# A change to a kernel

A Trainium2 kernel in raw Bass. Each change is traced through the code before it is run; then its result is given, and at the end why.

## The inputs

From the reference program:

~~~python
D_MODEL = 1024
BATCH = 1
SEQ = 128
DEPTH = 2
DEC_BATCH = 1
DEC_SEQ = 512
PAST_LEN = 128
GRID_W = 64
HEAD_DIM = 64
N_RET_HEADS = 8
N_NA_HEADS = 8
RET_WIDTH = N_RET_HEADS * HEAD_DIM
NA_WIDTH = N_NA_HEADS * HEAD_DIM
MIX_WIDTH = RET_WIDTH + NA_WIDTH
IN_WIDTH = 4 * RET_WIDTH + 3 * NA_WIDTH
D_FF = 2816
CONV_W = 3
CHUNK = 128
NA_KH_MAX = 8
NA_KW = 16
NA_QB = 16
NA_KB = 2 * NA_KW
ATTN_QBLOCK = 128
ROPE_BASE = 10000.0
EPS = 1e-6
NEG_INF = -1e9
kernel_name = "hymba_retention_natten_prefix_dit"
_drawn_inputs = setup_inputs
def setup_inputs(seed: int = 0) -> dict:
    key = jax.random.key(seed)
    ks = jax.random.split(key, 24)
    f32 = jnp.float32
    def nrm(k, shape, scale):
        return scale * jax.random.normal(k, shape, f32)
    decay_base = jnp.log(jnp.power(2.0, 5.0 + jnp.arange(N_RET_HEADS, dtype=f32)) - 1.0)
    return {
        'x_prompt': nrm(ks[0], (BATCH, SEQ, D_MODEL), 1.0),
        'x_sample': nrm(ks[1], (DEC_BATCH, DEC_SEQ, D_MODEL), 1.0),
        'c': nrm(ks[2], (DEC_BATCH, D_MODEL), 1.0),
        'cache_na_k': nrm(ks[3], (DEC_BATCH, DEPTH, PAST_LEN, N_NA_HEADS, HEAD_DIM), 1.0),
        'cache_na_v': nrm(ks[4], (DEC_BATCH, DEPTH, PAST_LEN, N_NA_HEADS, HEAD_DIM), 1.0),
        'state_ret_fwd': nrm(ks[5], (DEC_BATCH, DEPTH, N_RET_HEADS, HEAD_DIM, HEAD_DIM), 0.5),
        'state_ret_bwd': nrm(ks[6], (DEC_BATCH, DEPTH, N_RET_HEADS, HEAD_DIM, HEAD_DIM), 0.5),
        'c_ctx': nrm(ks[7], (D_MODEL,), 1.0),
        'ada_w': nrm(ks[8], (DEPTH, D_MODEL, 6 * D_MODEL), 0.5 * D_MODEL ** -0.5),
        'ada_b': nrm(ks[9], (DEPTH, 6 * D_MODEL), 0.02),
        'g_pre_mix': 1.0 + nrm(ks[10], (DEPTH, D_MODEL), 0.05),
        'g_post_mix': 1.0 + nrm(ks[11], (DEPTH, D_MODEL), 0.05),
        'g_pre_ffn': 1.0 + nrm(ks[12], (DEPTH, D_MODEL), 0.05),
        'g_post_ffn': 1.0 + nrm(ks[13], (DEPTH, D_MODEL), 0.05),
        'w_in': nrm(ks[14], (DEPTH, D_MODEL, IN_WIDTH), D_MODEL ** -0.5),
        'ret_decay_fwd': decay_base + nrm(ks[15], (DEPTH, N_RET_HEADS), 0.1),
        'ret_decay_bwd': decay_base + nrm(ks[16], (DEPTH, N_RET_HEADS), 0.1),
        'na_rpb': nrm(ks[17], (DEPTH, N_NA_HEADS, 2 * NA_KH_MAX - 1, 2 * NA_KW - 1), 0.5),
        'w_out': nrm(ks[18], (DEPTH, MIX_WIDTH, D_MODEL), MIX_WIDTH ** -0.5),
        'w_up': nrm(ks[19], (DEPTH, D_MODEL, 2 * D_FF), D_MODEL ** -0.5),
        'conv_w': nrm(ks[20], (DEPTH, CONV_W, 2 * D_FF), CONV_W ** -0.5),
        'conv_b': nrm(ks[21], (DEPTH, 2 * D_FF), 0.02),
        'w_down': nrm(ks[22], (DEPTH, D_FF, D_MODEL), D_FF ** -0.5),
    }
def setup_inputs(seed=0):
    import zlib
    import numpy as np
    out = dict(_drawn_inputs(seed))
    spreads = {}
    factors = {'state_ret_fwd': 8.0, 'state_ret_bwd': 8.0, 'conv_b': 5.187}
    for name, (base, spread) in spreads.items():
        noise = np.random.default_rng([zlib.crc32(name.encode()), seed]).standard_normal(out[name].shape)
        drawn = base * np.exp(spread * noise) if base else spread * noise
        out[name] = jnp.asarray(drawn.astype(out[name].dtype))
    for name, factor in factors.items():
        out[name] = (out[name] * factor).astype(out[name].dtype)
    return out
~~~

## The kernel

This version passes the check below. Parts that the changes do not touch are left out, as marked.

~~~python
from contextlib import ExitStack
import numpy as np
import concourse.bass as bass
from concourse import mybir
F32 = mybir.dt.float32
F32R = mybir.dt.float32r
ACT = mybir.ActivationFunctionType
ALU = mybir.AluOpType
AX = mybir.AxisListType
P = 128
D = 1024
DEPTH = 2
CTX = 128
# ... lines 14 to 20 stand in the diff
H = 8
HP = H // 2
F = 2816
KD = D // P
KF = F // P
W = 512
NB_IN = 7
W_IN_COL = [0, 1, 2, 3, 6, 5, 4]
B_TOK = 5
# ... lines 30 to 32 left out
SCALE = DH ** -0.5
# ... lines 34 to 39 left out
ADA = 6 * KD
ADA_FIRST = 2 * KD
# ... lines 42 to 49 stand in the diff
ROUNDS = GS // SLOTS
W_OUT0 = G_IN
W_UP0 = W_OUT0 + G_OUT
W_DOWN0 = W_UP0 + G_UP
# ... lines 54 to 61 left out
    return 8 * b + (q if q < 2 else q + 2)
# ... lines 63 to 69 stand in the diff
        n, i = divmod(col, ADA_FIRST // 2)
# ... lines 71 to 74 left out
NPAR = 256
GROUPS = HP + 1
PAIRS = [(g, i) for g in range(GROUPS) for i in range(NQB)]
# ... lines 78 to 80 left out
BIAS_W = 2 * BIAS_Z + 2 * P + 4 * CG * ROWS
# ... lines 82 to 100 left out
def build(nc, t):
    with ExitStack() as ctx:
        def sem(name):
            return ctx.enter_context(nc.semaphore(name))
        def sb(name, shape, dt=F32, stack=ctx):
            return stack.enter_context(nc.sbuf_tensor(name, shape, dt))
# ... lines 107 to 111 left out
        rope = sb("rope", [P, 2, NT - 1, DH])
        dist = sb("dist", [P, 2, P])
        qpos = sb("qpos", [P, 2, P])
# ... lines 115 to 118 left out
        cond_T = sb("cond_T", [P, KD, 2])
        par = sb("par", [P, DEPTH * NPAR])
# ... lines 121 to 133 left out
        rstd = sb("rstd", [P, NT])
# ... lines 135 to 145 left out
        with ExitStack() as s:
# ... lines 147 to 161 left out
            with ExitStack() as s2:
                bias = sb("bias", [P, H, BIAS_W], F32, s2)
# ... lines 164 to 169 left out
                pt = sb("pt", [P, 2, 2, 3 * P], F32, s2)
# ... lines 171 to 177 stand in the diff
        with ExitStack() as s:
            m = sb("m", [P, KF, TOK], F32, s)
            cv = sb("cv", [P, 4, TOK], F32, s)
            gb_ffn = sb("gb_ffn", [P, 2, D], F32, s)
            sq_ffn = sb("sq_ffn", [P, W], F32, s)
            y_ffn = sb("y_ffn", [P, NT, W], F32, s)
        bank = [ctx.enter_context(nc.psum_tensor(f"bank{i}", [P, 512], F32)) for i in range(8)]
        PER, PRIME, LEAD = {}, {}, {}
        def counted(name, per, prime=0, lead=0):
            s_ = sem(name)
            PER[s_], PRIME[s_], LEAD[s_] = per, prime, lead
# ... lines 189 to 194 stand in the diff
        raw_full = [counted(f"raw_full{i}", 16 * ROUNDS, 0, 16 * LEAD_ROUNDS) for i in range(SLOTS)]
# ... lines 196 to 198 left out
        w_used = counted("w_used", GW, 4)
# ... lines 200 to 213 left out
        norm_mod = counted("norm_mod", 2 * NT)
        norm_mod2 = counted("norm_mod2", 2 * NT)
        norm_hi = counted("norm_hi", 2 * NT)
        norm_lo = counted("norm_lo", 2 * NT)
# ... lines 218 to 257 left out
        gates_in = counted("gates_in", 16 * 2)
        y_done = counted("y_done", 4 * (NT - 1))
        y_sq = counted("y_sq", 4 * NT)
        y_copied = counted("y_copied", 2 * NT)
# ... lines 262 to 276 stand in the diff
        block = ctx.enter_context(nc.Block())
        def at(s_, layer, n):
            return layer * PER[s_] + (n + PRIME[s_] + LEAD[s_])
# ... lines 280 to 296 left out
        KQ_BANKS = [(4, 5), (6, 7), (0, 1), (2, 3)]
        NA_S = [(0, 1), (2, 3)]
        NA_T = (4, 5)
        NA_O = (6, 7)
        RET_BANKS = [(6, 7), (4, 5)]
        RET_OUT = [(2, 3), (0, 1)]
        out_bank = [[0, 1, 2, 3, 4], [5, 6, 7, 4, 5]]
        FFN_TP = [(0, 1), (2, 3), (0, 1), (6, 7), (6, 7)]
        def tp_banks(w, tt):
# ... lines 306 to 313 stand in the diff
                    rnd = r if layer is None else sp_.snap(r + (layer * ROUNDS + LEAD_ROUNDS))
                    for s in range(SLOTS):
                        src = t["stream"][s, bass.ds(rnd, 1), :, :].rearrange("o p n -> p (o n)")
                        sp_.wait_ge(raw_free[s], rnd + 1)
                        sp_.dma_start(raw[:, s, :], src).then_inc(raw_full[s], 16)
            stream(None, 0, 1)
            for dst, src in [(ident[:], t["ident"]), (x[:, 0, :], t["xp"]),
                             (x[:, 1:3, :], t["xs"][0:2 * P, :].rearrange("(i p) d -> p i d", p=P))]:
                sp_.dma_start(dst, src).then_inc(x_in, 16)
# ... lines 323 to 329 stand in the diff
                lay = slice(layer, layer + 1)
                for dst, src in [(dec[:, 0, :], t["dec_f"][lay].to_broadcast([P, H])),
                                 (dec[:, 1, :], t["dec_b"][lay].to_broadcast([P, H])),
                                 (st0[:], t["st0"][lay].rearrange("o p n -> p (o n)")),
# ... lines 334 to 340 stand in the diff
                sp_.wait_ge(st_done, at(st_done, layer, 1))
                sp_.dma_start(t["st"][lay].rearrange("o p n -> (o p) n"), stt[:]).then_inc(kv_out, 16)
                sp_.wait_ge(in_copied, at(in_copied, layer, 3 * NT))
                sp_.dma_start(t["nv"][lay].rearrange("o p n -> (o p) n"), vn[:, 0, :]).then_inc(kv_out, 16)
                sp_.dma_start(na_v[layer].rearrange("(i p) n -> p i n", p=P), vn[:]).then_inc(v_saved, 16)
# ... lines 346 to 404 left out
        def tile_done(b, tt, layer):
            if tt < NT - 1:
                return in_done, at(in_done, layer, (NT - 1) * b + tt + 1)
            return w_used, at(w_used, layer, 4 * b + 4)
# ... lines 409 to 426 stand in the diff
            return slice(tt * P, (tt + 1) * P)
        def gain(k, w, c):
# ... lines 429 to 435 stand in the diff
            return ap.rearrange("p (r g c) -> p g r c", g=NG, c=CG)
        def query_order(ap):
            return ap.rearrange("p (r j c) -> p j r c", j=NQB, c=CB)
        def tap(i, c, j, layer):
            return par[:, bass.ds(2 * j + (layer * NPAR + C_TAP + (i * 2 + c % 2) * KF + c // 2), 1)]
        @block.scalar
        def _(act):
# ... lines 443 to 447 left out
            def split_hi(g, layer):
                s, n = stream_of(g), width(g)
                act.wait_ge(*full(s, layer))
                act.wait_ge(w_used, at(w_used, layer, g - 3))
                act.activation(w_hi[:, g % 4, 0:n], raw[:, s % 4, 0:n], ACT.Copy).then_inc(hi_done, 1)
# ... lines 453 to 459 left out
            def scaled(w, tt, layer):
# ... lines 461 to 464 left out
                act.activation(xn[:, i % 2, :], x[:, tt, :], ACT.Copy, scale=rstd[:, tt:tt + 1]).then_inc(norm_x, 1)
            def modulate(w, tt, layer):
                i = NT * w + tt
                act.wait_ge(norm_tp, at(norm_tp, layer, i + 1))
                if layer or i >= 2:
# ... lines 470 to 476 stand in the diff
                i_.then_inc(norm_mod2, 1)
            def high(w, tt, layer):
                i = NT * w + tt
                act.wait_ge(norm_mod, at(norm_mod, layer, i + 1))
                act.wait_ge(norm_mod2, at(norm_mod2, layer, i + 1))
                act.activation(aT_hi[:, :, toks(tt)], tf[:, i % 2], ACT.Copy).then_inc(norm_hi, 1)
# ... lines 483 to 493 left out
            def qk_evac(b, layer):
                dst, scale = (kT, 1.0) if b else (qT, SCALE)
# ... lines 496 to 501 left out
            def kq_evac(b, a, layer):
                j = HP * (b - B_TOK) + a
                lo, hi = (bank[i] for i in KQ_BANKS[j % 4])
                dst, scale = (kT, 1.0) if b == B_TOK else (qT, SCALE)
                act.wait_ge(w_used, at(w_used, layer, 4 * b + a + 1))
                if b == B_TOK and a == 0:
# ... lines 508 to 514 stand in the diff
                    else:
                        out = dst[:, a, P:TOK].rearrange("p (j r c) -> p j r c", j=NQB, c=CB)[:, :, r0:r1, :]
                        i_ = act.activation(out, query_order(src), ACT.Copy, scale=scale)
                i_.then_inc(kq_T, 1)
            def tile_squares(w, n, tt, layer):
# ... lines 520 to 525 left out
                if n == 1:
                    act.wait_ge(y_base, at(y_base, layer, w + 1))
                    act.activation(std[:, tt:tt + 1], ssq[:, 1, tt:tt + 1], ACT.Sqrt, bias=base[:, tt:tt + 1],
                                   scale=1.0 / D).then_inc(post_std, 1)
            def half_squares(w, n, layer):
                for tt in range(NT):
                    tile_squares(w, n, tt, layer)
# ... lines 533 to 564 stand in the diff
            row_squares(0, 1, 0)
            scaled(0, 0, 0)
# ... lines 567 to 582 stand in the diff
                for b in range(NB_IN):
# ... lines 584 to 594 left out
                    for tt in range(NT):
# ... lines 596 to 598 left out
                        src = bank[in_bank(b, tt)][:]
# ... lines 600 to 666 left out
                with act.Fori(0, KF // 2) as j:
                    def gate_silu(c):
                        act.wait_ge(conv_done, at(conv_done, layer, 4 * j + c + 1))
                        act.activation(cv[:, c, :], cv[:, c, :], ACT.Silu).then_inc(silu_done, 1)
                    for c in range(4):
                        act.wait_ge(w_used, at(w_used, layer, 4 * j + W_UP0 + c + 1))
# ... lines 673 to 679 stand in the diff
# ... lines 680 to 682 left out
# ... lines 683 to 694 stand in the diff
# ... lines 695 to 698 left out
        def _(dve):
            def split_lo(g, layer):
                s, n = stream_of(g), width(g)
                dve.wait_ge(hi_done, at(hi_done, layer, g + 1))
                dve.tensor_tensor(w_lo[:, g % 4, 0:n], raw[:, s % 4, 0:n], w_hi[:, g % 4, 0:n].bitcast(F32),
                                  ALU.subtract).then_inc(raw_free[s % 4], 1)
# ... lines 705 to 709 left out
            def ada(col, layer):
                s = stream_ada(col)
                dve.wait_ge(*full(s, layer))
                n = col - ADA_FIRST if col >= ADA_FIRST else col + ADA - ADA_FIRST
                dve.wait_ge(ada_part, at(ada_part, layer, n))
                ada_products(col, raw[:, s % 4, :], s % 4, 0.0 if col < ADA_FIRST else
                             par[:, layer * NPAR + C_AB + col:layer * NPAR + C_AB + col + 1])
# ... lines 717 to 721 left out
            def row_scale(w, tt, layer):
                i = NT * w + tt
                dve.wait_ge(pre_std, at(pre_std, layer, i + 1))
                dve.reciprocal(rstd[:, tt:tt + 1], std[:, tt:tt + 1]).then_inc(pre_rstd, 1)
            def modulate(w, tt, layer):
# ... lines 727 to 736 stand in the diff
                dve.wait_ge(norm_hi, at(norm_hi, layer, i + 1))
                if layer and w == 0 and tt == 0:
                    dve.wait_ge(w_used, at(w_used, layer - 1, GW))
                dve.tensor_tensor(aT_lo[:, :, toks(tt)], tf[:, i % 2], aT_hi[:, :, toks(tt)].bitcast(F32),
                                  ALU.subtract).then_inc(norm_lo, 1)
            def mod_pre(layer, bias_in_place):
# ... lines 743 to 749 left out
                else:
                    ab = par[:, p + C_AB:p + C_AB + ADA_FIRST].rearrange("p (n e) -> p e n", e=2)
                    m2 = mod[:, 0:ADA_FIRST, :].rearrange("p (n e) c -> p e n c", e=2)
                    half = [P, ADA_FIRST // 2, 2]
# ... lines 754 to 798 left out
            def rotate(b, tts, layer):
                for tt in tts:
                    ps_ = bank[in_bank(b, tt)]
                    dve.wait_ge(*tile_done(b, tt, layer))
                    if b == 1:
                        dve.wait_ge(qk_tp, at(qk_tp, layer, tt + 1))
                    if tt == 0:
                        dve.tensor_copy(tm[:, 0, :], ps_[:]).then_inc(rope_done, 1)
                        continue
                    n = 3 * (4 * b + tt - 1)
                    src = ps_[:].rearrange("p (h g e f) -> p h g e f", h=H, g=2, e=2)
                    swp = t1[:, 1, :].rearrange("p (h g e f) -> p h g e f", h=H, g=2, e=2)
                    sin = rope[:, 1, tt - 1, :].rearrange("p (g e f) -> p g e f", g=2, e=2)
                    if tt > 1:
                        dve.wait_ge(rope_done, at(rope_done, layer, NT * b + tt))
                    dve.tensor_tensor(t1[:, 0, :].rearrange("p (h d) -> p h d", h=H),
                                      ps_[:].rearrange("p (h d) -> p h d", h=H),
                                      rope[:, 0, tt - 1, :].unsqueeze(1).to_broadcast([P, H, DH]),
                                      ALU.mult).then_inc(rope_part, 1)
                    for e_ in range(2):
                        dve.tensor_tensor(swp[:, :, :, e_, :], src[:, :, :, 1 - e_, :],
                                          sin[:, :, e_, :].unsqueeze(1).to_broadcast([P, H, 2, 16]),
                                          ALU.mult).then_inc(rope_part, 1)
                    dve.wait_ge(rope_part, at(rope_part, layer, n + 3))
                    dve.tensor_tensor(tm[:, tt, :], t1[:, 0, :], t1[:, 1, :], ALU.add).then_inc(rope_done, 1)
# ... lines 824 to 877 left out
            def group_norm(layer):
# ... lines 879 to 883 left out
                for i in range(NT):
# ... lines 885 to 890 left out
                    dve.tensor_tensor(x3, x3, gn[:, 3, tt, :].unsqueeze(2).to_broadcast([P, H, DH]),
                                      ALU.mult).then_inc(gn_step, 1)
                    dve.wait_ge(gn_step, at(gn_step, layer, n + 2))
                    dve.tensor_tensor(sg[:, tt, :], vt[:, tt].rearrange("p h d -> p (h d)"), sg[:, tt, :], ALU.mult).then_inc(ret_done, 1)
# ... lines 895 to 949 stand in the diff
            dve.wait_ge(cond_silu, 1)
            for col in range(1, ADA_FIRST, 2):
# ... lines 952 to 955 left out
                if col in (11, 13):
# ... lines 957 to 963 stand in the diff
                if tt + 2 < NT:
                    row_scale(0, tt + 2, 0)
                if tt == 0:
                    split_lo(0, 0)
                low(0, tt, 0)
# ... lines 969 to 974 stand in the diff
                dve.tensor_scalar(lgt[:, 0, :], lg_in, -1.0, None, ALU.mult).then_inc(lg_step, 1)
                dve.wait_ge(lg_step, at(lg_step, layer, 1))
                dve.tensor_tensor(lgt[:, 1, :], lg_in, lgt[:, 0, :], ALU.max).then_inc(lg_step, 1)
# ... lines 978 to 993 stand in the diff
                    if b == 1:
                        rotate(1, range(NT), layer)
# ... lines 996 to 1004 left out
                for tt in range(NT):
                    dve.wait_ge(mix_hi, at(mix_hi, layer, tt + 1))
                    dst = (slice(None), slice(0, HP), slice(tt * P, (tt + 1) * P))
                    dve.tensor_tensor(aT_lo[dst], blk(bank[MIX_BANKS[tt]][:]), aT_hi[dst].bitcast(F32),
                                      ALU.subtract).then_inc(mix_lo, 1)
                for i in range(NPU + 3):
# ... lines 1011 to 1044 left out
                    if i >= 6 and i % 4 == 2:
                        g = (i - 6) // 4
                        dve.wait_ge(mix_hi, at(mix_hi, layer, NT + g + 1))
                        src = bank[NA_O[g % 2]][:]
# ... lines 1049 to 1061 left out
                with dve.Fori(0, KF // 2) as j:
# ... lines 1063 to 1074 stand in the diff
                        dve.tensor_tensor(w_lo[:, c, :], raw[:, c, :], w_hi[:, c, :].bitcast(F32),
                                          ALU.subtract).then_inc(raw_free[c], 1)
                        if c >= 2:
                            s = c - 2
                            dve.wait_ge(silu_done, at(silu_done, layer, 2 * j + s + 1))
                            dve.tensor_tensor(m[:, bass.ds(2 * j + s, 1), :], cv[:, 2 * s:2 * s + 1, :],
# ... lines 1081 to 1094 stand in the diff
                                          ALU.subtract).then_inc(mlo_done, 1)
# ... lines 1096 to 1101 left out
        def _(pe):
# ... lines 1103 to 1106 left out
            def norm_transposes(w, tt, layer):
                i = NT * w + tt
                pe.wait_ge(norm_x, at(norm_x, layer, i + 1))
# ... lines 1110 to 1123 stand in the diff
                i_.then_inc(norm_tp, 1)
# ... lines 1125 to 1176 left out
            def kq_granule(b, a, layer):
# ... lines 1178 to 1181 left out
                elif j < 4:
# ... lines 1183 to 1189 stand in the diff
                        pe.matmul(out, wl, aT_hi[:, k, tok], start=k == 0, stop=False)
                    for out, tok in outs:
# ... lines 1192 to 1326 left out
            def second_half(tt, qs, layer):
# ... lines 1328 to 1333 left out
                for q in qs:
# ... lines 1335 to 1342 left out
                    if tt == NT - 1:
                        i_.then_inc(w_used, 1)
                if tt < NT - 1 and qs[-1] == 3:
# ... lines 1346 to 1352 stand in the diff
                    pe.matmul(out, wh, aT_lo[:, k, tok], start=False, stop=False)
                for out, tok in outs:
# ... lines 1355 to 1360 left out
            norm_transposes(0, 1, 0)
            for tt in range(NT):
# ... lines 1363 to 1369 stand in the diff
                    post = b - 1 in qk_blocks
# ... lines 1371 to 1425 left out
                for tt in range(NT):
                    second_half(tt, (0, 1), layer)
                    if tt >= 2:
                        norm_transposes(1, tt - 2, layer)
# ... lines 1430 to 1440 stand in the diff
                        up_product(c, (1,), k, True)
                with pe.Fori(1, KF // 2) as j:
                    for c in range(4):
                        pe.wait_ge(raw_free[c], at(raw_free[c], layer, j + (S_UP0 // 4 + 1)))
                        pe.wait_ge(conv_done, at(conv_done, layer, 4 * j + c - 3))
                        for k in range(KD):
# ... lines 1447 to 1469 stand in the diff
                                pe.wait_ge(y_copied, at(y_copied, layer, NT * n + (tt + 1)))
# ... lines 1471 to 1477 stand in the diff
                        if n == 1 and tt == 3 and layer + 1 < DEPTH:
                            norm_transposes(0, 0, layer + 1)
# ... lines 1480 to 1499 left out
    rope = np.stack([cos.reshape(LAT, DH), sin.reshape(LAT, DH)])
    rope = rope.reshape(2, NT - 1, P, DH).transpose(2, 0, 1, 3)
    p = np.arange(P)
    dist = np.maximum(np.stack([p[None, :] - p[:, None], p[:, None] - p[None, :]], 1), 0)
    qpos = np.broadcast_to(np.stack([p + 1, P - p])[None], (P, 2, P))
# ... lines 1505 to 1512 left out
def layout(inp):
# ... lines 1514 to 1517 left out
    par = np.zeros((DEPTH, NPAR, P), f)
    lead = np.zeros((ADA_FIRST, P, 1024), f)
    stream = np.zeros((DEPTH, GS, P, 1024), f)
    for l in range(DEPTH):
        par[l] = np.concatenate([np.asarray(inp[n][l]).reshape(-1, P) for n in
                                 ("conv_w", "conv_b", "ada_b", "g_pre_mix", "g_pre_ffn", "g_post_mix", "g_post_ffn")])
        cols = lambda w, c: w[:, c:c + P].reshape(KD, P, P).transpose(1, 0, 2).reshape(P, 1024)
        rows = lambda w, r, n, c: w[r * P:(r + n) * P, c:c + W].reshape(n, P, W).transpose(1, 0, 2).reshape(P, n * W)
# ... lines 1526 to 1532 left out
        for b in range(NB_IN):
            for q in range(4):
                if b >= B_TOK:
                    stream[l, stream_in(b, q)] = cols(inp["w_in"][l], W_IN_COL[b] * W + q * P)
                    continue
                stream[l, stream_in(b, q)] = rows(inp["w_in"][l], 2 * q, 2, W_IN_COL[b] * W)
# ... lines 1539 to 1546 stand in the diff
    a["par"] = par.transpose(2, 0, 1).reshape(P, DEPTH * NPAR)
    a["cond_T"] = a["cond"].reshape(2, KD, P).transpose(2, 1, 0)
# ... lines 1549 to 1578 left out
~~~

## The check

Each version is built for the chip and then run in the instruction-level simulator with its race detector on. The run must end, and the outputs must be finite and agree with the reference within bounds. A version can fail by a data race, a semaphore race, a deadlock, NaN or inf, wrong values, a read of memory that it has not written, or a refusal by the build. The simulator fills memory that was never written with NaN and refuses most reads of bytes that still belong to an earlier tile. The race detector takes semaphore waits and drains, with what follows from them, as order. Queue order serves between TensorE's matmuls and transposes, except in the row-tile case below; on another engine it does not order a compute instruction's write after an earlier compute instruction's read, whatever the distance. It also counts as data races, when nothing orders them, two engines on one PSUM bank and 32-partition quadrant, reads included; two matmuls from different row tiles of one tiling mode into one bank and quadrant; and two Pool instructions in which different Q7 cores both read or both write the same 16 partitions, the cores being counted from each operand's start partition. A wait on an engine's compute instruction covers its earlier compute instructions. Most reads of SBUF or PSUM bytes last written under another tensor's name are refused, padding included.

## Change 1, to the kernel above

~~~diff
--- before.py
+++ after.py
@@ -14,7 +14,8 @@
 LAT = 512
 TOK = CTX + LAT
 NT = TOK // P
-TH = TOK // 2
+TH = 2 * P
+KV = 4
 GRID_W = 64
 ROWS = LAT // GRID_W
 DH = 64
@@ -42,8 +43,11 @@
 G_IN = NB_IN * 4
 G_OUT = 2 * 4
 G_UP = 2 * KF
-DOWN_KT = [(2 * i, 2 * i + 1) for i in range(10)] + [(20,), (21,)]
-G_DOWN = 2 * len(DOWN_KT)
+KT_KEPT = KF - 4
+DOWN_KT = [[(2 * i, 2 * i + 1) for i in range(10)] + [(20,), (21,)],
+           [(20,), (21,), (18, 19)] + [(2 * i, 2 * i + 1) for i in range(9)]]
+G_HALF = len(DOWN_KT[0])
+G_DOWN = 2 * G_HALF
 GW = G_IN + G_OUT + G_UP + G_DOWN
 BIAS_ROUND = 12
 GS = ADA + GW
@@ -63,7 +67,7 @@
 def stream_out(q):
     return S_OUT0 + q + 2 * min(q // 2, 2)
 def stream_down(q):
-    n, i = divmod(q, len(DOWN_KT))
+    n, i = divmod(q, G_HALF)
     return S_DOWN0 + S_HALF * n + (i if i < 4 else 2 * i - 3)
 def stream_ada(col):
     if col < ADA_FIRST:
@@ -171,7 +175,7 @@
         with ExitStack() as s:
             xn = sb("xn", [P, 2, D], F32, s)
             tf = sb("tf", [P, 2, KD, P], F32, s)
-            zt = sb("zt", [P, D], F32, s)
+            zt = sb("zt", [P, W], F32, s)
             sq = sb("sq", [P, D], F32, s)
             y_mix = sb("y_mix", [P, NT, W], F32, s)
             gb_mix = sb("gb_mix", [P, 2, D], F32, s)
@@ -189,6 +193,7 @@
             return s_
         x_in = sem("x_in")
         cond_in = sem("cond_in")
+        gains_in = sem("gains_in")
         const_in = sem("const_in")
         y_out = sem("y_out")
         cond_silu = sem("cond_silu")
@@ -262,15 +267,15 @@
         y_base = counted("y_base", 2)
         post_std = counted("post_std", 2 * NT)
         post_rstd = counted("post_rstd", 2 * NT)
-        post_y = counted("post_y", 4 * NT)
+        post_y = counted("post_y", 2 * NT)
         x_done = counted("x_done", 2 * NT, 2 * NT)
         tap_mid = counted("tap_mid", G_UP)
         tap_left = counted("tap_left", 3 * G_UP)
         conv_done = counted("conv_done", G_UP, 4)
         silu_done = counted("silu_done", KF)
         m_done = counted("m_done", KF, 2)
-        mhi_done = counted("mhi_done", 2 * KF)
-        mlo_done = counted("mlo_done", 2 * KF)
+        mhi_done = counted("mhi_done", KF + KT_KEPT)
+        mlo_done = counted("mlo_done", KF + KT_KEPT)
         primed = sem("primed")
         gates = nc.dram_tensor("gates", [DEPTH, 2, 2, D], F32, kind="Internal").ap()
         na_v = nc.dram_tensor("na_v", [DEPTH, TOK, W], F32, kind="Internal").ap()
@@ -306,8 +311,8 @@
             return FFN_TP[tt] if w else (5 + 2 * tt % 3, 5 + (2 * tt + 1) % 3)
         @block.sync
         def _(sp_):
+            sp_.dma_start(cond_T[:], t["cond_T"]).then_inc(cond_in, 16)
             sp_.dma_start(cond[:].rearrange("p c d -> p (c d)"), t["cond"].to_broadcast([P, 2 * D])).then_inc(cond_in, 16)
-            sp_.dma_start(cond_T[:], t["cond_T"]).then_inc(cond_in, 16)
             sp_.wait_ge(primed, 1)
             def stream(layer, first, last):
                 with sp_.Fori(first, last) as r:
@@ -323,7 +328,9 @@
             stream(None, 1, 2)
             sp_.dma_start(x[:, 3:NT, :], t["xs"][2 * P:LAT, :].rearrange("(i p) d -> p i d", p=P)).then_inc(x_in, 16)
             stream(None, 2, LEAD_ROUNDS)
-            for dst, src in [(par[:], t["par"]), (rope[:], t["rope"]), (dist[:], t["dist"]), (qpos[:], t["qpos"]),
+            sp_.dma_start(par[:], t["par"]).then_inc(gains_in, 16)
+            stream(0, 0, 2)
+            for dst, src in [(rope[:], t["rope"]), (dist[:], t["dist"]), (qpos[:], t["qpos"]),
                              (kpos[:], t["kpos"]), (masks[:], t["masks"])]:
                 sp_.dma_start(dst, src).then_inc(const_in, 16)
             for layer in range(DEPTH):
@@ -334,7 +341,7 @@
                                  (ctx_kT[:], t["ctx_kT"][lay].rearrange("o p n -> p (o n)")),
                                  (ctx_v[:, :, 0:DH], t["ctx_v"][lay].rearrange("o p h d -> (o p) h d"))]:
                     sp_.dma_start(dst, src).then_inc(par_in, 16)
-                stream(layer, 0, BIAS_ROUND)
+                stream(layer, 0 if layer else 2, BIAS_ROUND)
                 for a in range(HP):
                     sp_.dma_start(bias[:, 2 * a:2 * a + 2, :].rearrange("p h k -> p (h k)"),
                                   t["bias"][lay, :, a, :].rearrange("o p n -> (o p) n")).then_inc(bias_in[a], 16)
@@ -409,18 +416,14 @@
         def half_done(w, n, tt, layer):
             if tt < NT - 1:
                 return y_done, at(y_done, layer, (NT - 1) * (2 * w + n) + tt + 1)
-            last = W_DOWN0 + len(DOWN_KT) * (n + 1) if w else W_OUT0 + 4 * (n + 1)
+            last = W_DOWN0 + G_HALF * (n + 1) if w else W_OUT0 + 4 * (n + 1)
             return w_used, at(w_used, layer, last)
-        def kt_free(q, layer):
-            n, kt = divmod(q, KF)
+        def kt_free(n, kt, layer):
             if n == 0 and kt < 4:
                 return at(w_used, layer, W_DOWN0)
-            if kt >= 4:
-                kt -= 4
-            else:
-                n, kt = 0, max(k for k in range(KF) if k % 4 == kt)
-            gi = next(i for i, kts in enumerate(DOWN_KT) if kt in kts)
-            return at(w_used, layer, W_DOWN0 + len(DOWN_KT) * n + gi + 1)
+            before = kt - 4 if kt >= 4 else max(k for k in range(KF) if k % 4 == kt)
+            gi = next(i for i, kts in enumerate(DOWN_KT[n]) if before in kts)
+            return at(w_used, layer, W_DOWN0 + G_HALF * n + gi + 1)
         def x_ready(w, tt, layer):
             return at(x_done, layer, NT * w + tt + 1 - NT)
         def toks(tt):
@@ -429,7 +432,10 @@
             f = 3 * KD * w + k
             return mod[:, KD + f, c:c + 1], mod[:, f, c:c + 1]
         def width(g):
-            return 512 if g >= W_DOWN0 and (g - W_DOWN0) % len(DOWN_KT) >= 10 else 1024
+            if g < W_DOWN0:
+                return 1024
+            n, i = divmod(g - W_DOWN0, G_HALF)
+            return W * len(DOWN_KT[n][i])
         def blk(ap):
             return ap.rearrange("p (a q) -> p a q", a=4)
         def key_order(ap):
@@ -470,7 +476,7 @@
                     act.wait_ge(norm_lo, at(norm_lo, layer, i - 1))
                 if tt == 0:
                     act.wait_ge(mod_done, at(mod_done, layer, MOD_ALL if w else MOD_PRE))
-                for k in range(HP, KD):
+                for k in range(KV, KD):
                     sc, sh = gain(k, w, 1 if tt else 0)
                     i_ = act.activation(tf[:, i % 2, k, :], bank[tp_banks(w, tt)[1]][:, (k - HP) * P:(k - HP + 1) * P],
                                         ACT.Identity, bias=sh, scale=sc)
@@ -508,7 +514,7 @@
                     act.wait_ge(kv_out, at(kv_out, layer, 32))
                     act.wait_ge(v_saved, at(v_saved, layer, 16))
                 act.activation(dst[:, a, 0:P], lo[:, 0:P], ACT.Copy, scale=scale)
-                for r0, r1, src in ((0, 3, lo[:, P:TH]), (3, ROWS, hi[:, 0:TH])):
+                for r0, r1, src in ((0, 2, lo[:, P:TH]), (2, ROWS, hi[:, 0:TOK - TH])):
                     if b == B_TOK:
                         out = dst[:, a, P:TOK].rearrange("p (g r c) -> p g r c", g=NG, c=CG)[:, :, r0:r1, :]
                         i_ = act.activation(out, key_order(src), ACT.Copy, scale=scale)
@@ -533,32 +539,38 @@
             def turn_ffn(layer):
                 for tt in range(NT):
                     tile_squares(0, 1, tt, layer)
-                    if tt >= 3:
-                        split_hi(W_UP0 + 2 * (tt - 3), layer)
+                    if tt == 4:
+                        split_hi(W_UP0 + 1, layer)
+                    if tt >= 2:
+                        high(1, tt - 2, layer)
                     if tt:
                         modulate(1, tt - 1, layer)
+                    if tt == 3:
+                        split_hi(W_UP0, layer)
                     row_squares(1, tt, layer)
-                    if tt:
-                        high(1, tt - 1, layer)
                     scaled(1, tt, layer)
-                    if tt >= 3:
-                        split_hi(W_UP0 + 2 * (tt - 3) + 1, layer)
+                split_hi(W_UP0 + 2, layer)
+                high(1, NT - 2, layer)
+                split_hi(W_UP0 + 3, layer)
                 modulate(1, NT - 1, layer)
                 high(1, NT - 1, layer)
             def turn_mix(layer):
                 split_hi(0, layer + 1)
+                split_hi(1, layer + 1)
                 for tt in range(NT):
+                    if tt == 2:
+                        high(0, 0, layer + 1)
+                        split_hi(2, layer + 1)
                     tile_squares(1, 1, tt, layer)
                     if tt == 2:
-                        split_hi(2, layer + 1)
+                        split_hi(3, layer + 1)
+                    if tt >= 3:
+                        high(0, tt - 2, layer + 1)
                     if tt:
                         modulate(0, tt - 1, layer + 1)
                     row_squares(0, tt, layer + 1)
-                    if tt:
-                        high(0, tt - 1, layer + 1)
                     scaled(0, tt, layer + 1)
-                    if tt in (1, 2):
-                        split_hi(1 if tt == 1 else 3, layer + 1)
+                high(0, NT - 2, layer + 1)
                 modulate(0, NT - 1, layer + 1)
                 high(0, NT - 1, layer + 1)
             row_squares(0, 0, 0)
@@ -567,16 +579,15 @@
             scaled(0, 1, 0)
             for tt in range(2, NT):
                 row_squares(0, tt, 0)
-            split_hi(0, 0)
             for tt in range(NT):
                 modulate(0, tt, 0)
                 high(0, tt, 0)
+                if tt == 0:
+                    for g in range(4):
+                        split_hi(g, 0)
                 if tt + 2 < NT:
                     scaled(0, tt + 2, 0)
-                if tt == 0:
-                    for g in range(1, 4):
-                        split_hi(g, 0)
-            act.wait_ge(const_in, 16 * 6)
+            act.wait_ge(const_in, 16 * 5)
             for layer in range(DEPTH):
                 act.wait_ge(lg_step, at(lg_step, layer, LG_ABS))
                 act.activation(lgt[:, 2, :], lgt[:, 1, :], ACT.Exp, scale=-1.0).then_inc(lg_exp, 1)
@@ -673,7 +684,7 @@
                         act.wait_ge(m_done, at(m_done, layer, 2 * j + c // 2 - 1))
                         bias_ = par[:, bass.ds(2 * j + (layer * NPAR + C_CB + (c % 2) * KF + c // 2), 1)]
                         act.activation(cv[:, c, 0:TH], bank[c][:, 0:TH], ACT.Identity, bias=bias_, scale=tap(1, c, j, layer))
-                        act.activation(cv[:, c, TH:TOK], bank[4 + c][:, 0:TH], ACT.Identity, bias=bias_,
+                        act.activation(cv[:, c, TH:TOK], bank[4 + c][:, 0:TOK - TH], ACT.Identity, bias=bias_,
                                        scale=tap(1, c, j, layer)).then_inc(tap_mid, 1)
                         act.wait_ge(raw_full[c], at(raw_full[c], layer, 16 * (j + (S_UP0 // 4 + 2))))
                         act.activation(w_hi[:, c, :], raw[:, c, :], ACT.Copy).then_inc(hi_done, 1)
@@ -683,12 +694,13 @@
                 for gi in range(G_DOWN):
                     if 2 <= gi and gi + 2 < G_DOWN:
                         split_hi(W_DOWN0 + gi + 2, layer)
-                    n, i = divmod(gi, len(DOWN_KT))
-                    if gi == len(DOWN_KT):
+                    n, i = divmod(gi, G_HALF)
+                    if gi == G_HALF:
                         half_squares(1, 0, layer)
-                    for kt in DOWN_KT[i]:
-                        q = KF * n + kt
-                        act.wait_ge(w_used, kt_free(q, layer))
+                    for kt in DOWN_KT[n][i]:
+                        if n and kt >= KT_KEPT:
+                            continue
+                        act.wait_ge(w_used, kt_free(n, kt, layer))
                         act.wait_ge(m_done, at(m_done, layer, kt + 1))
                         act.activation(m_hi[:, kt % 4, :], m[:, kt, :], ACT.Copy).then_inc(mhi_done, 1)
                 if layer + 1 < DEPTH:
@@ -727,10 +739,10 @@
                 i = NT * w + tt
                 dve.wait_ge(norm_tp, at(norm_tp, layer, i + 1))
                 dve.wait_ge(mod_done, at(mod_done, layer, MOD_ALL if w else MOD_PRE))
-                for k in range(HP):
+                for k in range(KV):
                     sc, sh = gain(k, w, 1 if tt else 0)
-                    i_ = dve.tensor_scalar(tf[:, i % 2, k, :], bank[tp_banks(w, tt)[0]][:, k * P:(k + 1) * P], sc, sh,
-                                           ALU.mult, ALU.add)
+                    src = bank[tp_banks(w, tt)[k // HP]][:, k % HP * P:(k % HP + 1) * P]
+                    i_ = dve.tensor_scalar(tf[:, i % 2, k, :], src, sc, sh, ALU.mult, ALU.add)
                 i_.then_inc(norm_mod, 1)
             def low(w, tt, layer):
                 i = NT * w + tt
@@ -895,55 +907,63 @@
             def post_tile(w, tt, layer):
                 gb, y = (gb_ffn, y_ffn) if w else (gb_mix, y_mix)
                 c, i = (0 if tt == 0 else 1), NT * w + tt
-                if tt == 0:
-                    dve.wait_ge(gates_in, at(gates_in, layer, 16 * 2))
                 dve.wait_ge(post_std, at(post_std, layer, i + 1))
                 dve.reciprocal(rstd[:, tt:tt + 1], std[:, tt:tt + 1]).then_inc(post_rstd, 1)
                 dve.wait_ge(post_rstd, at(post_rstd, layer, i + 1))
                 if tt:
                     dve.wait_ge(x_done, at(x_done, layer, i))
                 src = bank[tt if w else out_bank[1][tt]][:]
-                dve.scalar_tensor_tensor(zt[:, 0:W], y[:, tt, :], rstd[:, tt:tt + 1], gb[:, c, 0:W],
+                dve.scalar_tensor_tensor(x[:, tt, 0:W], y[:, tt, :], rstd[:, tt:tt + 1], x[:, tt, 0:W],
+                                         ALU.mult, ALU.add)
+                dve.scalar_tensor_tensor(zt[:], src, rstd[:, tt:tt + 1], gb[:, c, W:D],
                                          ALU.mult, ALU.mult).then_inc(post_y, 1)
-                dve.scalar_tensor_tensor(zt[:, W:D], src, rstd[:, tt:tt + 1], gb[:, c, W:D],
-                                         ALU.mult, ALU.mult).then_inc(post_y, 1)
-                dve.wait_ge(post_y, at(post_y, layer, 2 * i + 2))
-                dve.tensor_tensor(x[:, tt, :], x[:, tt, :], zt[:], ALU.add).then_inc(x_done, 1)
+                dve.wait_ge(post_y, at(post_y, layer, i + 1))
+                dve.tensor_tensor(x[:, tt, W:D], x[:, tt, W:D], zt[:], ALU.add).then_inc(x_done, 1)
             def turn_ffn(layer):
                 for tt in range(NT):
                     post_tile(0, tt, layer)
-                    if tt >= 3:
-                        split_lo(W_UP0 + 2 * (tt - 3), layer)
+                    if tt == 3:
+                        split_lo(W_UP0, layer)
+                    if tt >= 2:
+                        low(1, tt - 2, layer)
+                    if tt == 4:
+                        split_lo(W_UP0 + 1, layer)
+                    row_scale(1, tt, layer)
                     if tt:
                         modulate(1, tt - 1, layer)
-                    row_scale(1, tt, layer)
-                    if tt:
-                        low(1, tt - 1, layer)
-                    if tt >= 3:
-                        split_lo(W_UP0 + 2 * (tt - 3) + 1, layer)
+                split_lo(W_UP0 + 2, layer)
+                low(1, NT - 2, layer)
+                split_lo(W_UP0 + 3, layer)
                 modulate(1, NT - 1, layer)
                 low(1, NT - 1, layer)
             def turn_mix(layer):
                 mod_pre(layer + 1, True)
                 split_lo(0, layer + 1)
+                split_lo(1, layer + 1)
                 for tt in range(NT):
+                    if tt == 2:
+                        low(0, 0, layer + 1)
+                        split_lo(2, layer + 1)
                     post_tile(1, tt, layer)
                     if tt == 2:
-                        split_lo(2, layer + 1)
+                        split_lo(3, layer + 1)
+                    if tt >= 3:
+                        low(0, tt - 2, layer + 1)
+                    row_scale(0, tt, layer + 1)
                     if tt:
                         modulate(0, tt - 1, layer + 1)
-                    row_scale(0, tt, layer + 1)
-                    if tt:
-                        low(0, tt - 1, layer + 1)
-                    if tt in (1, 2):
-                        split_lo(1 if tt == 1 else 3, layer + 1)
+                    if tt >= 3:
+                        ada(ADA_FIRST + tt - 3, layer + 1)
+                low(0, NT - 2, layer + 1)
                 modulate(0, NT - 1, layer + 1)
+                rotate(0, (0,), layer + 1)
                 low(0, NT - 1, layer + 1)
             def first_half(w, layer):
-                y = y_ffn if w else y_mix
+                y, gb = (y_ffn, gb_ffn) if w else (y_mix, gb_mix)
+                dve.wait_ge(gates_in, at(gates_in, layer, 16 * 2))
                 for tt in range(NT):
                     dve.wait_ge(y_sq, at(y_sq, layer, 2 * NT * w + tt + 1))
-                    dve.tensor_copy(y[:, tt, :], bank[tt][:]).then_inc(y_copied, 1)
+                    dve.tensor_tensor(y[:, tt, :], bank[tt][:], gb[:, 1 if tt else 0, 0:W], ALU.mult).then_inc(y_copied, 1)
                 dve.wait_ge(y_sq, at(y_sq, layer, 2 * NT * w + NT))
                 dve.tensor_scalar(base[:], ssq[:, 0, :], 1.0 / D, EPS, ALU.mult, ALU.add).then_inc(y_base, 1)
             dve.wait_ge(primed, 1)
@@ -957,7 +977,7 @@
                     row_scale(0, col // 2 - 5, 0)
             for slot in range(SLOTS):
                 dve.wait_ge(raw_free[slot], 1 + LEAD_ROUNDS)
-            dve.wait_ge(const_in, 16 * 6)
+            dve.wait_ge(gains_in, 16)
             mod_pre(0, False)
             for tt in range(NT):
                 modulate(0, tt, 0)
@@ -969,6 +989,11 @@
                 if tt == 0:
                     for g in range(1, 4):
                         split_lo(g, 0)
+                if tt in (1, 2):
+                    ada(ADA_FIRST + tt - 1, 0)
+                if tt == 3:
+                    dve.wait_ge(const_in, 16 * 5)
+                    rotate(0, (0,), 0)
             for layer in range(DEPTH):
                 dve.wait_ge(par_in, at(par_in, layer, 80))
                 lg_in = dec[:].rearrange("p a h -> p (a h)")
@@ -978,16 +1003,13 @@
                 for b in range(NB_IN):
                     col = ADA_FIRST + 4 * (b + 1)
                     if b == 0:
-                        ada(ADA_FIRST, layer)
-                        ada(ADA_FIRST + 1, layer)
-                        rotate(0, (0, 1), layer)
+                        rotate(0, (1, 2), layer)
                     split_lo(4 * (b + 1), layer)
                     split_lo(4 * (b + 1) + 1, layer)
                     if b == 0:
-                        rotate(0, (2, 3), layer)
+                        rotate(0, (3, 4), layer)
                         ada(ADA_FIRST + 2, layer)
                         ada(ADA_FIRST + 3, layer)
-                        rotate(0, (4,), layer)
                     ada(col, layer)
                     ada(col + 1, layer)
                     split_lo(4 * (b + 1) + 2, layer)
@@ -1063,12 +1085,12 @@
                     for c in range(4):
                         t_ = cv[:, c, :]
                         dve.wait_ge(tap_mid, at(tap_mid, layer, 4 * j + c + 1))
-                        for lo, ps_, n in ((0, bank[c], CTX - 1), (CTX, bank[c], TH - CTX), (TH, bank[4 + c], TH - 1)):
-                            dve.scalar_tensor_tensor(t_[:, lo + 1:lo + 1 + n], ps_[:, lo % TH:lo % TH + n], tap(0, c, j, layer),
+                        for lo, ps_, n in ((0, bank[c], CTX - 1), (CTX, bank[c], TH - CTX), (TH, bank[4 + c], TOK - TH - 1)):
+                            dve.scalar_tensor_tensor(t_[:, lo + 1:lo + 1 + n], ps_[:, lo - (TH if lo >= TH else 0):lo - (TH if lo >= TH else 0) + n], tap(0, c, j, layer),
                                                      t_[:, lo + 1:lo + 1 + n], ALU.mult, ALU.add).then_inc(tap_left, 1)
                         dve.wait_ge(tap_left, at(tap_left, layer, 12 * j + 3 * c + 3))
-                        for lo, ps_, n in ((1, bank[c], CTX - 1), (CTX + 1, bank[c], TH - CTX - 1), (TH, bank[4 + c], TH)):
-                            i_ = dve.scalar_tensor_tensor(t_[:, lo - 1:lo - 1 + n], ps_[:, lo % TH:lo % TH + n], tap(2, c, j, layer),
+                        for lo, ps_, n in ((1, bank[c], CTX - 1), (CTX + 1, bank[c], TH - CTX - 1), (TH, bank[4 + c], TOK - TH)):
+                            i_ = dve.scalar_tensor_tensor(t_[:, lo - 1:lo - 1 + n], ps_[:, lo - (TH if lo >= TH else 0):lo - (TH if lo >= TH else 0) + n], tap(2, c, j, layer),
                                                           t_[:, lo - 1:lo - 1 + n], ALU.mult, ALU.add)
                         i_.then_inc(conv_done, 1)
                         dve.wait_ge(hi_done, at(hi_done, layer, 4 * j + (W_UP0 + 4 + c + 1)))
@@ -1081,14 +1103,16 @@
                                               cv[:, 2 * s + 1:2 * s + 2, :], ALU.mult).then_inc(m_done, 1)
                 for gi in range(G_DOWN):
                     if 2 <= gi and gi + 2 < G_DOWN:
-                        n, i = divmod(gi + 2, len(DOWN_KT))
+                        n, i = divmod(gi + 2, G_HALF)
                         if i >= 4:
                             ada(ADA_FIRST // 2 * n + i - 4, layer)
                         split_lo(W_DOWN0 + gi + 2, layer)
-                    n, i = divmod(gi, len(DOWN_KT))
-                    if gi == len(DOWN_KT):
+                    n, i = divmod(gi, G_HALF)
+                    if gi == G_HALF:
                         first_half(1, layer)
-                    for kt in DOWN_KT[i]:
+                    for kt in DOWN_KT[n][i]:
+                        if n and kt >= KT_KEPT:
+                            continue
                         q = KF * n + kt
                         dve.wait_ge(mhi_done, at(mhi_done, layer, q + 1))
                         dve.tensor_tensor(m_lo[:, kt % 4, :], m[:, kt, :], m_hi[:, kt % 4, :].bitcast(F32),
@@ -1110,14 +1134,16 @@
                 for half, b in enumerate(tp_banks(w, tt)):
                     if w == 0:
                         if tt + half >= 2:
-                            pe.wait_ge(norm_hi, at(norm_hi, layer, i - 1 + half))
+                            pe.wait_ge(norm_mod, at(norm_mod, layer, i - 1 + half))
+                            pe.wait_ge(norm_mod2, at(norm_mod2, layer, i - 1 + half))
                     elif tt < 2:
                         pe.wait_ge(y_copied, at(y_copied, layer, 2 * tt + half + 1))
                         pe.wait_ge(y_sq, at(y_sq, layer, 2 * tt + half + 1))
                     elif tt == 3:
                         pe.wait_ge(x_done, at(x_done, layer, 3))
                     else:
-                        pe.wait_ge(norm_hi, at(norm_hi, layer, NT + (1 if tt == 2 else 4)))
+                        pe.wait_ge(norm_mod, at(norm_mod, layer, NT + (1 if tt == 2 else 4)))
+                        pe.wait_ge(norm_mod2, at(norm_mod2, layer, NT + (1 if tt == 2 else 4)))
                     for a in range(HP):
                         k = HP * half + a
                         i_ = pe.transpose(bank[b][:, a * P:(a + 1) * P], xn[:, i % 2, k * P:(k + 1) * P], ident[:])
@@ -1183,7 +1209,7 @@
                     pe.wait_ge(in_copied, at(in_copied, layer, 2 * NT + (1, 3, NT)[j - 1]))
                 else:
                     pe.wait_ge(kq_T, at(kq_T, layer, j - 3))
-                outs = [(bank[KQ_BANKS[j % 4][i]][:, 0:TH], slice(TH * i, TH * (i + 1))) for i in range(2)]
+                outs = [(bank[KQ_BANKS[j % 4][i]][:, 0:n], slice(TH * i, TH * i + n)) for i, n in enumerate((TH, TOK - TH))]
                 for k in range(KD):
                     wh, wl = w_hi[:, g % 4, k * P:(k + 1) * P], w_lo[:, g % 4, k * P:(k + 1) * P]
                     for out, tok in outs:
@@ -1346,7 +1372,7 @@
                     i_.then_inc(y_done, 1)
             def up_product(c, halves_, k, last):
                 wh, wl = w_hi[:, c, k * P:(k + 1) * P], w_lo[:, c, k * P:(k + 1) * P]
-                outs = [(bank[c + 4 * i][:, 0:TH], slice(TH * i, TH * (i + 1))) for i in halves_]
+                outs = [(bank[c + 4 * i][:, 0:(TH, TOK - TH)[i]], slice(TH * i, (TH, TOK)[i])) for i in halves_]
                 for out, tok in outs:
                     pe.matmul(out, wl, aT_hi[:, k, tok], start=k == 0, stop=False)
                 for out, tok in outs:
@@ -1363,7 +1389,7 @@
                 first_block(tt, 0)
                 if tt + 2 < NT:
                     norm_transposes(0, tt + 2, 0)
-            pe.wait_ge(const_in, 16 * 6)
+            pe.wait_ge(const_in, 16 * 5)
             for layer in range(DEPTH):
                 for b in range(1, B_TOK):
                     in_granule(b, 0, layer)
@@ -1430,11 +1456,13 @@
                     second_half(tt, (2, 3), layer)
                 for c in range(4):
                     pe.wait_ge(raw_free[c], at(raw_free[c], layer, S_UP0 // 4 + 1))
-                    pe.wait_ge(norm_lo, at(norm_lo, layer, NT + 3))
+                    pe.wait_ge(norm_lo, at(norm_lo, layer, NT + 2))
+                    if c == 2:
+                        norm_transposes(1, 4, layer)
                     for k in range(KD):
                         up_product(c, (0,), k, False)
-                    if c in (0, 2):
-                        norm_transposes(1, 3 + c // 2, layer)
+                    if c == 0:
+                        norm_transposes(1, 3, layer)
                 pe.wait_ge(norm_lo, at(norm_lo, layer, 2 * NT))
                 for c in range(4):
                     for k in range(KD):
@@ -1447,23 +1475,26 @@
                             up_product(c, (0, 1), k, True)
                 pe.wait_ge(conv_done, at(conv_done, layer, G_UP))
                 for n in range(2):
-                    by_tile = 3 * n
+                    by_tile = 2 * n
                     def down_ready(i):
                         s = stream_down(i)
                         pe.wait_ge(raw_free[s % 4], at(raw_free[s % 4], layer, S_HALF // 4 * n + (s // 4 + 1)))
-                        pe.wait_ge(mlo_done, at(mlo_done, layer, KF * n + (DOWN_KT[i][-1] + 1)))
+                        kt = DOWN_KT[n][i][-1]
+                        if n == 0 or kt < KT_KEPT:
+                            pe.wait_ge(mlo_done, at(mlo_done, layer, KF * n + kt + 1))
                     def down_tile(i, tt):
-                        for kk, kt in enumerate(DOWN_KT[i]):
+                        kts = DOWN_KT[n][i]
+                        for kk, kt in enumerate(kts):
                             q = kt % 4
                             tok = slice(tt * P, (tt + 1) * P)
                             i_ = mm3(bank[tt][:], m_hi[:, q, tok], m_lo[:, q, tok],
                                      w_hi[:, i % 4, kk * W:(kk + 1) * W], w_lo[:, i % 4, kk * W:(kk + 1) * W],
-                                     kt == 0, kt == KF - 1)
+                                     i == 0 and kk == 0, i == G_HALF - 1 and kk == len(kts) - 1)
                         if tt == NT - 1:
                             i_.then_inc(w_used, 1)
-                        elif i == len(DOWN_KT) - 1:
+                        elif i == G_HALF - 1:
                             i_.then_inc(y_done, 1)
-                    for i in range(len(DOWN_KT) - by_tile):
+                    for i in range(G_HALF - by_tile):
                         down_ready(i)
                         for tt in range(NT):
                             if i == 0:
@@ -1471,7 +1502,7 @@
                                 pe.wait_ge(y_sq, at(y_sq, layer, NT * n + (NT + tt + 1)))
                             down_tile(i, tt)
                     for tt in range(NT):
-                        for i in range(len(DOWN_KT) - by_tile, len(DOWN_KT)):
+                        for i in range(G_HALF - by_tile, G_HALF):
                             if tt == 0:
                                 down_ready(i)
                             down_tile(i, tt)
@@ -1539,8 +1570,8 @@
         for n in range(2):
             for q in range(4):
                 stream[l, stream_out(4 * n + q)] = rows(inp["w_out"][l], 2 * q, 2, n * W)
-            for i, kts in enumerate(DOWN_KT):
-                stream[l, stream_down(len(DOWN_KT) * n + i), :, 0:len(kts) * W] = rows(inp["w_down"][l], kts[0], len(kts), n * W)
+            for i, kts in enumerate(DOWN_KT[n]):
+                stream[l, stream_down(G_HALF * n + i), :, 0:len(kts) * W] = rows(inp["w_down"][l], kts[0], len(kts), n * W)
         for j in range(KF):
             for g in range(2):
                 stream[l, S_UP0 + 2 * j + g] = cols(inp["w_up"][l], (g * KF + j) * P)
~~~

### Trace

1. Hunks in order.
- Constants: TH 320 to 256, KV = 4, DOWN_KT now one list per half, KT_KEPT = 18, G_HALF = 12.
- `stream_down`, `half_done`, `width` and `kt_free` follow those lists.
- `zt` shrinks to [P, 512]. `gains_in` is new, post_y goes to 2·NT, and mhi_done/mlo_done go to 40.
- SP: cond_T is loaded first, par goes on gains_in, two layer-0 rounds come early, const_in is 80.
- ACT: `modulate` range named KV; `kq_evac` splits at row 2; both turns and the start-up are reordered; the conv evacuation uses 256 and 384.
- DVE: `modulate` source; `post_tile` updates x in place; both turns reordered; `first_half` multiplies by gb; ada and rotate moved; conv bounds; down loop.
- PE: transposes wait norm_mod/norm_mod2 instead of norm_hi; kq and up outputs are 256 and 384 wide; the up prologue waits norm_lo NT+2; tile 4's transposes move to before c == 2; down order.
- Host: w_down rows follow the per-half order.

2. Down order. Half 0 leaves kt 18, 19, 20, 21 in m_hi slots 2, 3, 0, 1. Half 1 begins (20), (21), (18,19), so those slots are reused unconverted. At i = 3, kt 0 takes slot 0: `before` = 20, gi = 0, so the wait is W_DOWN0+13, the end of group 12. kt 4 waits for kt 0's group (i = 3), value W_DOWN0+16. The last, kt 16, has before = 12 in i = 9. Each `before` is the slot's true previous owner.

3. Counts. Half 1 uses q = 22+kt for kt 0..17, giving values 23..40, which matches KF+KT_KEPT = 40. Widths are 512, 512, 1024 for i = 0, 1, 2, matching the host's `len(kts) * W`. Start is i == 0, kk == 0 and stop is the last of i == 11. With by_tile = 2, groups 10 and 11 hold kt 14..17 in slots 2, 3, 0, 1, all distinct, so holding both back is feasible.

4. `post_tile`. The first half writes x in place with y already gained by gb; algebraically this is the old product. The zt instruction increments post_y and its wait at i+1 covers the in-place x write before it. The next tile's zt write follows `dve.wait_ge(x_done, at(x_done, layer, i))`. For tt == 0 of w = 1, the row_scale waits on ACT's squares have already carried the earlier adds. The issue of the gates DMAs is in left-out lines, so whether the earlier gates_in wait can stall is not shown.

5. Shapes. 256 + 384 = 640, and 384 fp32 is 1536 bytes, inside a 2 KiB bank. Latent tokens in `lo` number 128 = 2 rows of 64, and `hi` holds 6 rows. The conv index subtracts TH only for lo ≥ 256, where `% TH` would give the same offset for 256. n = 383 and 384 stay in the bank.

6. tf reuse without the norm_hi wait on PE. Could DVE `modulate(j)` overwrite tf while `high(j-2)` or `low(j-2)` reads? DVE issues low(j-1) before modulate(j); it waits norm_hi of tile j-1, which waits norm_mod of tile j-1, issued after low(j-2). Both readers are ordered. ACT waits norm_lo for tile i-2. The w = 0 banks rotate over three, and norm_mod plus norm_mod2 at i-1+half name the last reader of each.

7. Start-up. Round 1 of layer 0 needs round 0's slots freed; splits 0..3 at tt == 0 need only par (`gains_in`), so const_in is not behind a cycle. DVE waits const_in 80 before its first rotate.

8. The up prologue. PE, after `second_half(4, (2, 3))`, does for c = 0:
`pe.wait_ge(raw_free[c], at(raw_free[c], layer, S_UP0 // 4 + 1))`
`pe.wait_ge(norm_lo, at(norm_lo, layer, NT + 2))`
then `up_product(c, (0,), k, False)`. Its output is `bank[c + 4 * i][:, 0:256]`, that is bank 0, from tokens 0..255. The aT operands (tiles 0, 1) are covered by NT+2. Is bank 0 free?

9. `FFN_TP = [(0, 1), (2, 3), (0, 1), (6, 7), (6, 7)]` is unchanged. Tile 2's transposes therefore lie in banks 0 and 1, placed by PE inside the tt = 4 trip of the second-half loop. Their readers are DVE `modulate(1, 2)` (k 0..3, bank 0) and ACT `modulate(1, 2)` (k 4..7, bank 1).

10. DVE's `turn_ffn` at tt = 3 runs: post_tile(0,3); split_lo(36), which increments raw_free[0]; low(1,1), which brings norm_lo to NT+2; row_scale(1,3), which waits pre_std for tile 3; and only then modulate(1,2). Both semaphores PE waits on are thus raised by instructions ahead of the bank 0 read. The old value NT+3 needed low(1,2), which follows modulate(1,2); the new value does not.

11. Does another edge close it? split_lo(36) waits hi_done for split_hi(36), which ACT issues after its own modulate(1,2); that frees bank 1 only. The PE waits for tile 2's transposes concern tile 0 (NT+1). `norm_transposes(1, 3, layer)` comes after c = 0's product. The second_half lines are partly left out, but they precede the up prologue, and tile 4's result is not something DVE's modulate(1,2) produces. No printed line orders the DVE read of bank 0 before the matmul's write.

12. This is a write after read across engines on bank 0, all four quadrants, and also a collision on one bank and quadrant. The Trainium skill's PSUM page says such accesses are not arbitrated and must be guarded by bank and quadrant. If the write lands first, modulated values would be wrong too, but the detector sees the missing order first.

13. Remaining places. For c = 2, norm_transposes(1,4) waits norm_mod NT+4, issued by DVE at tt = 4; ACT's modulate(1,3) needs tile 3's transposes, issued after c = 0. DVE's split_lo(38) for c = 2 comes after modulate(1,3). No cycle appears. In `turn_mix`, rotate(0,(0,)) needs tile 0's first block only.

14. Weighing. The down reorder, tf reuse and post_tile hold. The unprotected access is PE's up product c = 0 into bank 0 against DVE's modulate(1,2), met in layer 0 with no dependence on data. The forecast is a data race reported there, with only left-out lines as doubt.

Verdict before the run: it fails with a data race (chance of passing: 5 in 100).

### Result

The version failed with a data race.

~~~text
PsumBankConflict: PSUM bank conflict (core 0): PE WRITE(bank0) and the earlier DVE READ(bank0) both use PSUM bank 0, partitions 0-31, and nothing orders them: the earlier instruction is DVE instruction #485 and engine PE is only synchronized with DVE instructions through #482.
Prior Instruction I-3216 : DVE TensorScalarPtr out=[dt.float32@tf_set+1152:[[2048, 128], [1, 128]]] in=[dt.float32@bank0_set+128:[[512, 128], [1, 128]], dt.float32@mod_set+67:[[96, 128], [1, 1]], dt.float32@mod_set+51:[[96, 128], [1, 1]]] op0=AluOpType.mult reverse0=False op1=AluOpType.add reverse1=False apply_transpose=False is_tensor_scalar_addr=False is_scalar_tensor_tensor=False is_tensor_tensor_scan=False negate_second_output=False 
Current Instruction I-6932 :  PE Matmult wait:S[norm_lo]>=7 out=[dt.float32@bank0_set:[[512, 128], [1, 256]]] in=[dt.float32r@aT_hi_set:[[5120, 128], [1, 256]], dt.float32r@w_lo_set:[[4096, 128], [1, 128]]] start_tensor_calc=True stop_tensor_calc=False tile_size=(128, 128) tile_position=(0, 0) 
~~~

## Trying a fix

Steps 8 to 12 found this: norm_lo>=7 is NT+2; DVE #485 is modulate(1, 2) at k=1 reading bank0, past #482. A repair can order that read before PE's c=0 write: norm_mod at NT+3 does so and keeps the lowered norm_lo wait.

~~~diff
--- before.py
+++ after.py
@@ -1458,4 +1458,5 @@
                     pe.wait_ge(raw_free[c], at(raw_free[c], layer, S_UP0 // 4 + 1))
                     pe.wait_ge(norm_lo, at(norm_lo, layer, NT + 2))
+                    pe.wait_ge(norm_mod, at(norm_mod, layer, NT + 3))
                     if c == 2:
                         norm_transposes(1, 4, layer)
~~~

The NT+3 increment sits on the k=3 instruction of modulate(1, 2), so it covers all four reads of bank 0. Bank 1 is already ordered through split_lo(37), split_hi(37) and ACT's modulate(1, 2). Tile 2's transposes precede the wait and tile 3's follow it, so no cycle arises. The remaining risk is a second fault in turn_mix or the reordered down loop, which the first run never reached and which partly rests on left-out lines. Chance of passing: 82 in 100.

The patched version passed the check.

The pass confirms that the added order is enough for the check, including `turn_mix` and the down loop; the patched version was not run on a chip. The patch cures the fault: the write now follows all four reads. It gives up any overlap of that first product with `modulate(1, 2)` and keeps the lower `norm_lo` wait. The line repeats for every `c`; once before the loop would serve.

## Why change 1 failed

Before the change bank 0 was protected by the wait on `norm_lo` at `NT + 3`: `low(1, 2)` raised it, and the DVE issued that after its read in `modulate(1, 2)`. The lower value still covers the operands, but no longer the bank.

The deciding rule, in the Trainium skill's PSUM page: two engines on one bank and quadrant need an order. That page measures collisions as errors with wrong data, so on a chip the collision error and wrong data are to be expected if the two overlap in time; this was not run.

The trace in hindsight. The forecast was right, and by the real cause: steps 8 to 11 found it, step 10 deciding.

Step 7 is false in "need only par (`gains_in`)": the DVE splits at `tt == 0` also wait `hi_done`, and ACT's `split_hi` waits `full(s, layer)` and `w_used`. The conclusion there, no cycle, is not contradicted.

Step 2 calls kt 16 "The last"; kt 17 is converted after it, with 13 as its `before`, also in i = 9, so the argument stands. The count of 40 for `mhi_done` and the waits at W_DOWN0+13 and W_DOWN0+16 hold on recount.

Step 4 left the issue of the gates loads open, and step 11 rested partly on left-out `second_half` lines; the message confirms that nothing there orders the pair. The patched version's pass shows that the down reorder, `tf` reuse and `gates_in` wait satisfy the check.

To carry over. When a wait is lowered, list every access that the old value ordered, by issue order or through other waits, including PSUM readers of a bank that the waiting engine is about to write, not just the operands it reads.
